# A change to a kernel

A Trainium2 kernel in raw Bass. Each change is traced through the code before it is run; then its result is given, and at the end why.

## The inputs

From the reference program:

~~~python
D_MODEL = 1024
BATCH = 1
SEQ = 512
DEPTH = 2
N_MIXERS = 2
N_MLA = (DEPTH + 1) // 2
N_HGRN = DEPTH // 2
MLA_HEADS = 8
MLA_Q_LORA = 512
MLA_KV_LORA = 256
MLA_NOPE = 128
MLA_ROPE = 64
MLA_V = 128
ROPE_BASE = 10000.0
ATTN_BLOCK = 128
HGRN_HEADS = 8
HGRN_DK = D_MODEL // HGRN_HEADS
HGRN_DV = D_MODEL // HGRN_HEADS
HGRN_CHUNK = 32
D_FF = 4 * D_MODEL
EPS = 1e-6
DEPTH_2 = 1
HEAD_DIM = 64
DSA_HEADS = 16
DSA_KV_DIM = 64
IDX_HEADS = 8
IDX_DIM = 32
DSA_TOPK = 256
NSA_HEADS = 16
NSA_KV_HEADS = 2
NSA_GROUP = NSA_HEADS // NSA_KV_HEADS
CMP_BLOCK = 32
CMP_STRIDE = 16
SEL_BLOCK = 64
SEL_TOPN = 4
WINDOW = 512
SSD_INNER = 2 * D_MODEL
SSD_HEAD_DIM = 64
SSD_HEADS = SSD_INNER // SSD_HEAD_DIM
SSD_GROUPS = 4
SSD_HPG = SSD_HEADS // SSD_GROUPS
SSD_STATE = 128
SSD_CONV_DIM = SSD_INNER + 2 * SSD_GROUPS * SSD_STATE
CONV_WIDTH = 4
SSD_CHUNK = 128
D_FF_2 = 4 * D_MODEL
Q_BLOCK = 128
NEG = -1e30
D_IN = sum(IN_SPLITS)
_drawn_inputs = setup_inputs
def setup_inputs(seed=0):
    out = dict(first_inputs(seed))
    for name, value in second_inputs(seed + 1).items():
        if name != "x":
            out[name + "_2"] = value
    return out
def setup_inputs(seed=0):
    import zlib
    import numpy as np
    out = dict(_drawn_inputs(seed))
    spreads = {}
    factors = {'hgrn_lb_logits': 8.0,
     'norm1_g_2': 6.174,
     'dsa_q_norm_2': 8.0,
     'dsa_k_norm_2': 8.0,
     'nsa_q_norm_2': 8.0,
     'nsa_k_norm_2': 8.0,
     'nsa_cmp_pos_2': 8.0,
     'ssd_conv_b_2': 8.0,
     'ssd_d_2': 8.0,
     'ssd_norm_g_2': 8.0,
     'norm2_g_2': 4.874}
    for name, (base, spread) in spreads.items():
        noise = np.random.default_rng([zlib.crc32(name.encode()), seed]).standard_normal(out[name].shape)
        drawn = base * np.exp(spread * noise) if base else spread * noise
        out[name] = jnp.asarray(drawn.astype(out[name].dtype))
    for name, factor in factors.items():
        out[name] = (out[name] * factor).astype(out[name].dtype)
    return out
~~~

## The kernel

This version passes the check below. Parts that the changes do not touch are left out, as marked.

~~~python
from contextlib import ExitStack
import numpy as np
import concourse.bass as bass
from concourse import mybir
P = 128
F32 = mybir.dt.float32
F32R = mybir.dt.float32r
I32 = mybir.dt.int32
ALU = mybir.AluOpType
ACT = mybir.ActivationFunctionType
AX_X = mybir.AxisListType.X
T = 512
D = 1024
NT = D // P
QT = T // P
RING = 4
BLK = 8
# ... lines 18 to 20 left out
TOPK = 128
# ... lines 22 to 29 left out
GRPS, HPG = 4, 8
# ... lines 31 to 45 left out
FIRST = {}
N_BLOCKS = 0
for _name, _n in COUNTS:
    FIRST[_name] = N_BLOCKS
    N_BLOCKS += _n
SPLITS = [(FIRST["mlp0_up0"], FIRST["nsa_cmp"]), (FIRST["nsa_out"], N_BLOCKS)]
def is_split(b):
    return any(lo <= b < hi for lo, hi in SPLITS)
# ... lines 54 to 114 left out
class Memory:
    def __init__(self, nc, ctx):
# ... lines 117 to 120 left out
        self.ring = sb("ring", RING, BLK * P)
# ... lines 122 to 124 left out
        self.sq = sb("sq", 2, T)
        self.ssum = sb("ssum", T)
        self.root = sb("root", 96)
        self.inv = sb("inv", 96)
        def at(name, place, *free, dt=F32):
            return nc.alloc_sbuf_tensor_at(name, [P, *free], dt, offset=START + 4 * place)
# ... lines 131 to 141 left out
        self.a_lo = at("a_lo", 28672, NT, T, dt=F32R)
# ... lines 143 to 145 left out
        tiles = lambda x: x.rearrange("p s (b t) -> p (s b) t", t=T)
        self.in_hi, self.in_lo = tiles(self.ring_hi), tiles(self.ring_lo)
        self.ps = ctx.enter_context(nc.psum_tensor("ps", [P, 8 * T], F32))
    def sem(self, name):
        if name not in self.sem_of:
            self.sem_of[name] = self.new_sem(name)
        return self.sem_of[name]
    def past(self, name, kind):
        names = list(NORMS)
        return sum(NORMS[n][KINDS.index(kind)] for n in names[:names.index(name)])
    def norm_bank(self, name):
        return self.bank(6 if name.startswith("norm_") else 7)
    def bank(self, b, rows=slice(0, P)):
        return self.ps[rows, b * T:(b + 1) * T]
    def t(self, name, n, rows=slice(0, P), at=0):
        return self.tab[rows, TABS[name] + at:TABS[name] + at + n]
    def c(self, name, k=0, rows=slice(0, P)):
        return self.col[rows, COLS[name] + k:COLS[name] + k + 1]
# ... lines 164 to 172 left out
def stream_weights(sp, M, wall, blocks):
    for u in range(RING):
        sp.dma_start(M.ring[:, u, :], wall[u]).then_inc(M.sem(f"weights_in{u}"), 16)
    def load(b, i=None):
        step = 0 if i is None else i * RING
        if is_split(b - RING):
            sp.wait_ge(M.sem("blocks_split"), step + (splits_before(b - RING) + 1))
        else:
            sp.wait_ge(M.sem("blocks_used"), step + (b - RING + 1))
        src = wall[b] if i is None else wall[bass.ds(step + b, 1), :, :].rearrange("a p n -> (a p) n")
        sp.dma_start(M.ring[:, b % RING, :], src).then_inc(M.sem(f"weights_in{b % RING}"), 16)
    edges = sorted({RING, blocks} | {e + RING for pair in SPLITS for e in pair if e + RING < blocks})
    for start, end in zip(edges, edges[1:]):
# ... lines 186 to 190 left out
        for b in range(start + turns * RING, end):
            load(b)
# ... lines 193 to 222 stand in the diff
def block_tile(M, b, j):
    return M.ring[:, b % RING, j * P:(j + 1) * P]
def wait_block(pe, M, b, i=None, step=0):
    need = 16 * (b // RING + 1)
    pe.wait_ge(M.sem(f"weights_in{b % RING}"), need if i is None else i * (16 * step // RING) + need)
def gemm_pe(pe, M, name, tiles, per_tile, rhs, unroll, banks=4, looped=True, first_wait=None):
    used, free = M.sem("blocks_used"), M.sem(f"{name}_free")
    def tile(i, u):
        pe.wait_ge(free, u + 1 if i is None else i * unroll + (u + 1))
        for blk in range(per_tile):
            b = FIRST[name] + u * per_tile + blk
            wait_block(pe, M, b, i, unroll * per_tile)
# ... lines 235 to 250 left out
    pe.matmul(out, w_hi, hi, start=start, stop=False)
    pe.matmul(out, w_hi, lo, start=False, stop=False)
    return pe.matmul(out, w_lo, hi, start=False, stop=stop)
def gemm_split_pe(pe, M, name, tiles, per_tile, hi, lo, unroll, banks=4, first_wait=None, looped=True):
    used, free = M.sem("blocks_used"), M.sem(f"{name}_free")
    def tile(i, u, wait=None):
        pe.wait_ge(free, u + 1 if i is None else i * unroll + (u + 1))
        for blk in range(per_tile):
            b = FIRST[name] + u * per_tile + blk
            wait_split(pe, M, b, i, unroll * per_tile)
# ... lines 261 to 266 left out
    for u in range(unroll if looped else tiles):
        tile(None, u, first_wait if u == 0 else None)
    if looped:
# ... lines 270 to 283 stand in the diff
                tile(i, u)
    else:
        for u in range(tiles):
            tile(None, u)
def gemm_ready(eng, M, name, tiles, banks):
    eng.wait_ge(M.sem(f"{name}_free"), banks + tiles)
def norm_act(act, M, name, src, n, dim):
    for k in range(n):
        if k >= 2:
            act.wait_ge(M.sem("norm_summed"), k - 1 + M.past(name, "summed"))
        act.activation(M.sq[:, k % 2, :], src(k), ACT.Square).then_inc(M.sem("norm_squared"), 1)
    norm_act_root(act, M, name, dim)
def norm_act_root(act, M, name, dim):
    act.wait_ge(M.sem("norm_total"), 1 + M.past(name, "total"))
    act.activation(M.root[:, 0:QT], M.norm_bank(name)[:, 0:QT], ACT.Sqrt, bias=M.eps, scale=1.0 / dim)\
       .then_inc(M.sem("norm_root"), 1)
def norm_total_pe(pe, M, bank, src, first=True, last=True):
# ... lines 301 to 309 left out
    pe.wait_ge(M.sem("norm_summed"), n + M.past(name, "summed"))
# ... lines 311 to 318 left out
        dve.wait_ge(M.sem("norm_squared"), k + 1 + M.past(name, "squared"))
        if k == 0:
            dve.tensor_copy(M.ssum[:, :], M.sq[:, 0, :]).then_inc(M.sem("norm_summed"), 1)
# ... lines 322 to 324 left out
               .then_inc(M.sem("norm_summed"), 1)
# ... lines 326 to 364 left out
def att_divide_dve(dve, M, A, V, n, base, gate=None):
# ... lines 366 to 385 left out
    for at, n_col in ((0, 512), (512, 384), (1024, 384)):
        c = act.activation(V.pt[:, at:at + n_col], M.ps[:, 3 * T + at:3 * T + at + n_col], ACT.Copy)
    c.then_inc(M.sem(f"{A}_kept"), 1)
def att_out_pe(pe, M, A, V, n, base, values, bank, rows=slice(0, P)):
# ... lines 390 to 396 left out
        p0, at = M.carve(at, 1280)
        p1, at = M.carve(at, 1280)
        self.p = [p0, p1]
        self.pt, at = M.carve(at, 1408)
        self.top, at = M.carve(at, 2, QT)
        self.ntop, at = M.carve(at, 2, QT)
        self.sum, at = M.carve(at, 2, QT)
        self.inv, at = M.carve(at, 2, QT)
        self.end = at
def tile_at(buf, t):
# ... lines 407 to 429 stand in the diff
        b = M.big
# ... lines 431 to 445 left out
def rope_angles_dve(dve, M, R):
# ... lines 447 to 451 left out
    for out, quarter in ((R.ra, 0.0), (R.rb, 0.25)):
# ... lines 453 to 462 left out
        dve.tensor_scalar(R.rest, R.rest, quarter * TURN, PI, ALU.add, ALU.min)
# ... lines 464 to 477 stand in the diff
def rope_swap_act(act, R, src):
    act.activation(R.ra, src, ACT.Copy)
# ... lines 480 to 496 left out
        b, at = FIRST["mla_rope"] + pair // 2, 4 * (pair % 2)
# ... lines 498 to 502 left out
            mm.then_inc(M.sem("blocks_used"), 1)
# ... lines 504 to 516 left out
        mm.then_inc(M.sem("blocks_used"), 1)
# ... lines 518 to 547 left out
        act.wait_ge(M.sem("blocks_used"), FIRST["mla_rope"] + pair // 2 + 1)
# ... lines 549 to 551 left out
        act.wait_ge(M.sem("blocks_used"), FIRST["mla_heads"] + h + 1)
# ... lines 553 to 567 left out
def mla_dve(dve, M, R):
# ... lines 569 to 584 left out
    for h in range(MLA_H):
# ... lines 586 to 592 stand in the diff
def split_before(name):
    names = list(SPLIT_NORMS)
    return sum(SPLIT_NORMS[n] for n in names[:names.index(name)])
def split_norm_dve(dve, M, name, src, gain, hi, lo, before=None):
    def scale(k):
# ... lines 598 to 615 left out
def split_input_dve(dve, M, name, gain, lo, before=None):
    split_norm_dve(dve, M, name, lambda k: M.h[:, k, :], gain, lambda k: M.a_hi[:, k, :], lambda k: lo[:, k, :], before)
# ... lines 618 to 624 left out
def mlp_pe(pe, M, name, norm, a_lo):
    for part in range(2):
        if part:
            gemm_ready(pe, M, f"{name}_down0", NT, 2)
        gemm_split_pe(pe, M, f"{name}_up{part}", HALF, 1, lambda k: M.a_hi[:, k, :], lambda k: a_lo[:, k, :], 4,
                      first_wait=None if part else wait_scaled(pe, M, norm))
        pe.wait_ge(M.sem(f"{name}_hidden"), HALF * (part + 1) + 2)
        gemm_split_pe(pe, M, f"{name}_down{part}", NT, 2, lambda k: M.hid_hi[:, k, :], lambda k: M.hid_lo[:, k, :],
                      2, banks=2)
# ... lines 634 to 639 stand in the diff
        return act.activation(M.sq[:, u % 2, :], M.bank(u % 4), ACT.Relu)
    gemm_out(act, M, f"{name}_up{part}", HALF, 1, 4, 4, move, given=(part == 0))
def hidden_dve(dve, M, name, part):
    if part == 0:
        dve.drain().then_inc(M.sem(f"{name}_hidden"), 2)
    else:
        dve.wait_ge(M.sem("blocks_used"), FIRST[f"{name}_up1"])
    with dve.Fori(0, HALF // 4) as i:
        for u in range(4):
            dve.wait_ge(M.sem(f"{name}_up{part}_free"), i * 4 + (u + 5))
            dve.tensor_tensor(M.ssum[:, :], M.sq[:, u % 2, :], M.sq[:, u % 2, :], ALU.mult)
# ... lines 651 to 656 stand in the diff
def mlp_act(act, M, name, norm):
    mlp_input_act(act, M, name, norm)
    down = f"{name}_down1"
    hidden_act(act, M, name, 0)
# ... lines 661 to 685 stand in the diff
    def __init__(self, M):
        b = M.big
        (self.sq, self.f, self.sg, self.v, self.k, self.logf, self.b, self.d_ref, self.d_last,
# ... lines 689 to 696 left out
        small = lambda n, k=1: M.extra[:, 3, 8 * n:8 * (n + k)]
# ... lines 698 to 705 stand in the diff
    t = [R.tmp[:, n, :] for n in range(5)]
    dve.tensor_tensor(t[0], l0, l1, ALU.max)
# ... lines 708 to 715 stand in the diff
    dve.drain()
# ... lines 717 to 727 left out
def hgrn_pe(pe, M, R):
    used = M.sem("blocks_used")
    readers = ["hg_banks_free", "hg_banks_free", "hg_v", "hg_gate_free"]
    def project(j, i, ahead, between=None):
        b = FIRST["hgrn_heads"] + 4 * ahead + j
        pe.wait_ge(M.sem("blocks_split"), i * 4 + (splits_before(b) + 1))
# ... lines 734 to 822 left out
        act.wait_ge(M.sem("blocks_used"), i * 4 + (FIRST["hgrn_heads"] + 4 * ahead + 3))
# ... lines 824 to 828 left out
        act.wait_ge(M.sem("blocks_used"), i * 4 + (FIRST["hgrn_heads"] + 4 * (ahead + 1)))
# ... lines 830 to 838 left out
        act.activation(R.e_neg, R.d_ref, ACT.Exp, scale=-1.0).then_inc(M.sem("hg_exp"), 1)
# ... lines 840 to 863 left out
def hgrn_dve(dve, M, R):
# ... lines 865 to 869 left out
    def front(i, ahead):
# ... lines 871 to 877 left out
        dve.wait_ge(M.sem("hg_logf"), i + (ahead + 1))
# ... lines 879 to 884 left out
        dve.wait_ge(M.sem("hg_exp"), i * 4 + (4 * ahead + 2))
        dve.tensor_tensor(R.q_rel, R.sq, R.e_ref, ALU.mult)
        dve.tensor_tensor(R.k_rel, R.k, R.e_neg, ALU.mult)
        dve.drain().then_inc(M.sem("hg_rel"), 1)
# ... lines 889 to 894 stand in the diff
        dve.drain().then_inc(M.sem("hg_gate_free"), 1)
    def body(i, nxt):
# ... lines 897 to 922 left out
        split_dve(dve, R.norm, tile_at(R.y_hi, i), tile_at(R.y_lo, i)).then_inc(M.sem("hg_y_split"), 1)
# ... lines 924 to 927 left out
# ... lines 928 to 934 stand in the diff
SCALE_64 = 0.125
def head_norms_pe(pe, M, name, n):
    for k in range(n):
        pe.wait_ge(M.sem("norm_squared"), k + 1 + M.past(name, "squared"))
# ... lines 939 to 941 left out
        mm.then_inc(M.sem("norm_summed"), 1)
    pe.wait_ge(M.sem("norm_inverse"), 1 + M.past(name, "inverse"))
    for k in range(n):
        if k >= 2:
            pe.wait_ge(M.sem("norm_scaled"), k - 1 + M.past(name, "scaled"))
# ... lines 947 to 951 left out
    for k, src in enumerate(srcs):
        if k >= 2:
            act.wait_ge(M.sem("norm_summed"), k - 1 + M.past(name, "summed"))
        act.activation(M.sq[:, k % 2, :], src, ACT.Square).then_inc(M.sem("norm_squared"), 1)
    n = len(srcs)
    act.wait_ge(M.sem("norm_summed"), n + M.past(name, "summed"))
# ... lines 958 to 963 left out
    for k, (src, gain) in enumerate(zip(srcs, gains)):
# ... lines 965 to 968 left out
class Pairs:
    def __init__(self, M, name, unroll, q, att, staged, kinds, y, more=None):
        self.more = more
        self.name, self.unroll, self.q, self.att, self.staged, self.kinds, self.y = \
# ... lines 973 to 981 left out
    def stage_pool(self, pool, M):
        A, per, each = self.name, len(self.units), len(self.units) // self.unroll
# ... lines 984 to 997 left out
    def pe(self, pe, M, extra=None):
        A, V, per = self.name, self.att, len(self.units)
# ... lines 1000 to 1007 left out
        def turn(i, nxt):
            for n, (u, half, kind) in enumerate(self.units):
# ... lines 1010 to 1015 left out
                first = kind == 0
                if extra and kind == 0:
                    extra(i, u, half, bank)
                    first = False
# ... lines 1020 to 1030 left out
    def act(self, act, M):
        A, V, per = self.name, self.att, len(self.units)
# ... lines 1033 to 1044 left out
    def dve(self, dve, M, gate=None):
        A, V, per = self.name, self.att, len(self.units)
# ... lines 1047 to 1066 left out
    used, blocks = M.sem("blocks_used"), 1 + per_tile
# ... lines 1068 to 1083 left out
def branch_out_act(act, M, name, per_tile, unroll):
    with act.Fori(0, NT // unroll) as i:
        for u in range(unroll):
            act.wait_ge(M.sem(f"{name}_free"), i * unroll + (u + 1))
            act.wait_ge(M.sem("blocks_used"), i * (unroll * (1 + per_tile)) + FIRST[name] + u * (1 + per_tile) + 1)
            act.activation(M.sq[:, u % 2, :], M.bank(2 * (u % 2)), ACT.Sigmoid).then_inc(M.sem("gates_ready"), 1)
def branch_out_dve(dve, M, name, per_tile, unroll, before, first=False, last=False):
    dve.drain().then_inc(M.sem(f"{name}_free"), 2)
# ... lines 1092 to 1097 stand in the diff
            m = tile_at(M.m, t)
            if first:
                dve.tensor_tensor(m, M.bank(2 * (u % 2) + 1), M.sq[:, u % 2, :], ALU.mult)
            else:
                dve.tensor_tensor(M.ssum[:, :], M.bank(2 * (u % 2) + 1), M.sq[:, u % 2, :], ALU.mult)
# ... lines 1103 to 1108 stand in the diff
    dve.wait_ge(M.sem(f"{name}_y"), PAIRS)
    for k in range(NT):
        split_dve(dve, y[:, k, :], M.hid_hi[:, k, :], M.hid_hi[:, NT + k, :]).then_inc(M.sem("y_split"), 1)
def branch_of_pairs_pe(pe, M, name, before):
    branch_out_pe(pe, M, f"{name}_out", M.hid_hi[:, 0:NT, :], M.hid_hi[:, NT:2 * NT, :], 1, 2,
                  lambda blk: pe.wait_ge(M.sem("y_split"), before + NT))
# ... lines 1115 to 1126 left out
        self.mask, at = M.carve(self.att.end, 1280)
        self.staged, at = M.carve(at, 4, T)
        self.iw, at = M.carve(at, QT, 8)
        self.best, at = M.carve(at, 8)
# ... lines 1131 to 1133 left out
    used, free = M.sem("blocks_used"), M.sem("dsa_in_free")
# ... lines 1135 to 1146 left out
    for n, src in enumerate((R.value_t, R.proj[:, 5, :])):
# ... lines 1148 to 1166 left out
        act.wait_ge(M.sem("blocks_used"), FIRST["dsa_in"] + t + 1)
# ... lines 1168 to 1199 left out
def dsa_ready_dve(dve, M, R):
    dve.memset(R.ikz, 0.0)
# ... lines 1202 to 1207 stand in the diff
        s = R.mask[:, CAUSAL_AT[i]:CAUSAL_AT[i] + S_LEN[i]]
# ... lines 1209 to 1214 left out
            n += 1
# ... lines 1216 to 1221 stand in the diff
# ... lines 1222 to 1225 left out
                   [M.c("dsa_k")] + [M.c("dsa_q")] * 8)
# ... lines 1227 to 1245 stand in the diff
assert T <= 512, "the window of 512 tokens holds all keys up to the query"
class Nsa:
# ... lines 1248 to 1262 left out
        self.masks, at = M.carve(self.att.end, 2, 1280)
        self.staged, at = M.carve(at, 2, T)
        self.pt_staged, at = M.carve(at, 2, 2 * P)
        self.vcmp, at = M.carve(at, 4, 32)
        self.vz, at = M.carve(at, QT, P)
        self.gates, at = M.carve(at, 48, QT)
        self.imp, at = M.carve(at, 8, SEL_N)
        self.z, at = M.carve(at, 8, 36)
        self.rank, at = M.carve(at, 64)
        self.gt, at = M.carve(at, 8, 64)
        self.eq, at = M.carve(at, 8, 64)
        self.scores, at = M.carve(at, 8, SEL_N)
        self.top, at = M.carve(at, 16)
        self.sum, at = M.carve(at, 16)
        self.part, at = M.carve(at, P)
# ... lines 1278 to 1280 left out
    def stage_pt(self, pool, i, u):
        for half in range(2):
            at = i * (2 * P) + (8 * P * half + u * P)
            src = self.pt_flat[:, at:at + P] if isinstance(i, int) else self.pt_flat[:, bass.ds(at, P)]
            pool.tensor_copy(self.pt_staged[:, half, u * P:(u + 1) * P], src)
def nsa_pe(pe, M, R):
    used = M.sem("blocks_used")
# ... lines 1288 to 1295 left out
                mm = pe.matmul(M.bank(4 + n)[:, 0:NCMP], block_tile(M, FIRST["nsa_cmp"] + b, 2 * j + n),
                               src[:, l, :], start=(l == 0), stop=(l == 31))
        mm.then_inc(used, 1)
    gemm_ready(pe, M, "nsa_in", 15, 4)
    for n, src in enumerate((R.vs, R.vw, R.ng)):
# ... lines 1301 to 1332 left out
def nsa_act(act, M, R):
# ... lines 1334 to 1338 left out
    act.wait_ge(M.sem("blocks_used"), FIRST["nsa_cmp"] + 8)
# ... lines 1340 to 1355 left out
    for n in range(4):
        act.wait_ge(M.sem("nsa_cmp_less_top"), n + 1)
        act.activation(R.p[:, n, :], R.p[:, n, :], ACT.Exp).then_inc(M.sem("nsa_cmp_exp"), 1)
# ... lines 1359 to 1363 left out
def nsa_dve(dve, M, R):
    dve.memset(R.kcmp, 0.0)
    dve.memset(R.vcmp, 0.0)
# ... lines 1367 to 1372 stand in the diff
        for part in range(2):
            at = COLS["cmp_pos"] + 32 * n + 16 * part
            pos = M.col[:, at:at + 16].unsqueeze(2).broadcast_to([P, 16, NCMP])
# ... lines 1376 to 1381 stand in the diff
    wide = lambda x: x.unsqueeze(2).broadcast_to([P, 16, 32])
    four = lambda x: x.unsqueeze(1).broadcast_to([P, 4, P])
# ... lines 1384 to 1394 left out
    for n in range(4):
# ... lines 1396 to 1409 left out
        part = R.part.rearrange("p (i n) -> p i n", n=32)
# ... lines 1411 to 1422 left out
    for r in range(8):
        own = R.imp[:, r, :].unsqueeze(2).broadcast_to([P, 8, 8])
        other = R.imp[:, r, :].unsqueeze(1).broadcast_to([P, 8, 8])
        square = lambda x: x.rearrange("p (a b) -> p a b", b=8)
# ... lines 1427 to 1429 left out
    dve.tensor_tensor(R.eq, R.eq, M.t("before", 64).unsqueeze(1).broadcast_to([P, 8, 64]), ALU.mult)
# ... lines 1431 to 1446 left out
        at = i * 2 + (16 * (kind + 1) + 8 * half + u)
# ... lines 1448 to 1450 left out
def input_norm_pe(pe, M, name):
    for k in range(NT):
        pe.wait_ge(M.sem("norm_squared"), k + 1 + M.past(name, "squared"))
        mm = norm_total_pe(pe, M, M.norm_bank(name), M.sq[:, k % 2, :], first=(k == 0), last=(k == NT - 1))
        mm.then_inc(M.sem("norm_summed"), 1)
# ... lines 1456 to 1468 stand in the diff
def input_norm_dve(dve, M, name, gain):
    norm_dve_root(dve, M, name)
    scale_dve(dve, M, name, lambda k: M.h[:, k, :], lambda k: M.a[:, k, :], gain, NT)
STEPS = 10
N_STATE = QT - 1
class Ssd:
    def __init__(self, M):
        tiles = [M.big[:, n, :] for n in range(16)]
        at = 0
        for _ in range(21):
# ... lines 1479 to 1481 left out
        self.conv = [take(6), take(6)]
# ... lines 1483 to 1503 left out
    used = M.sem("blocks_used")
# ... lines 1505 to 1553 left out
        bank = 6 if pair % 2 == 0 else 3
# ... lines 1555 to 1568 left out
    for n, src in enumerate((R.acum, R.dt)):
# ... lines 1570 to 1596 left out
def ssd_act(act, M, R):
    def project(g, s):
        n = STEPS * g + s + 1
        if s < 6:
            act.wait_ge(M.sem("ssd_conv"), 6 * g + s + 1)
            src = R.conv[g % 2][s]
        else:
            act.wait_ge(M.sem("blocks_used"), FIRST["ssd_in"] + n + 1)
            src = M.bank(n % 2)
# ... lines 1606 to 1610 left out
    def mix(g, s):
# ... lines 1612 to 1614 left out
        if 1 <= s <= 8:
# ... lines 1616 to 1618 left out
            act.activation(R.c_dec[e % 2], M.bank(4 + e % 2), ACT.Exp).then_inc(M.sem("ssd_exp_c"), 1)
            act.activation(R.decay[e % 2], R.decay[e % 2], ACT.Exp).then_inc(M.sem("ssd_decay"), 1)
    def squares(s):
        for k in ssd_squares(s):
            act.wait_ge(M.sem("ssd_y"), k + 1)
            if k >= 2:
# ... lines 1625 to 1632 stand in the diff
    for n, dst in enumerate((R.acol, R.dtc)):
        act.activation(dst, M.bank(2 + n).rearrange("p (c x) -> p c x", c=QT)[:, :, 0:32], ACT.Copy)
    act.drain().then_inc(M.sem("ssd_dt_kept"), 1)
    project(0, 2)
# ... lines 1637 to 1643 stand in the diff
    for g in range(GRPS):
        for s in range(STEPS):
# ... lines 1646 to 1662 left out
def ssd_dve(dve, M, R):
    dve.drain().then_inc(M.sem("ssd_free"), 2)
    r32 = slice(0, 32)
    def project(g, s):
        n = STEPS * g + s + 1
        if s < 6:
            dve.wait_ge(M.sem("blocks_used"), FIRST["ssd_in"] + n + 1)
            tile = 4 * g + s if s < 4 else (16 + g if s == 4 else 20 + g)
            w = [M.c("conv_w", 24 * k + tile) for k in range(4)]
            out, src = R.conv[g % 2][s], M.bank(n % 2)
            dve.tensor_scalar(out, src, w[3], M.c("conv_b", tile), ALU.mult, ALU.add)
            dve.drain()
            for back in (1, 2, 3):
                dve.scalar_tensor_tensor(out=out[:, back:T], in0=src[:, 0:T - back], scalar=w[3 - back],
                                         in1=out[:, back:T], op0=ALU.mult, op1=ALU.add)
# ... lines 1678 to 1688 stand in the diff
    def states(g):
# ... lines 1690 to 1727 left out
    def sums(s):
        for k in ssd_squares(s):
            dve.wait_ge(M.sem("norm_squared"), k + 1 + M.past("ssd_norm", "squared"))
# ... lines 1731 to 1734 left out
            dve.drain().then_inc(M.sem("norm_summed"), 1)
# ... lines 1736 to 1746 left out
    dve.memset(R.dt, 0.0)
# ... lines 1748 to 1756 stand in the diff
    dve.drain()
# ... lines 1758 to 1779 left out
    dve.wait_ge(M.sem("ssd_last"), 1)
# ... lines 1781 to 1787 stand in the diff
        for s in range(STEPS):
# ... lines 1789 to 1801 left out
    def scale():
        split_norm_dve(dve, M, "ssd_norm", lambda k: R.y[:, k, :], lambda k: M.c("ssd_norm", k),
                       lambda k: M.hid_lo[:, k, :], lambda k: M.hid_hi[:, k, :])
# ... lines 1805 to 1816 stand in the diff
            x = R.conv[g % 2][s]
            pool.tensor_tensor(x, x, R.sig[n % 2], ALU.mult).then_inc(M.sem("ssd_x"), 1)
    def mix(g, s):
# ... lines 1820 to 1828 left out
        if 1 <= s <= 8:
            e = s - 1
            pool.wait_ge(M.sem("ssd_exp_c"), 8 * g + e + 1)
# ... lines 1832 to 1838 stand in the diff
        for s in range(STEPS):
            if s != 1:
                mix(g, s)
            if g + 1 < GRPS:
# ... lines 1843 to 1859 stand in the diff
    mlp_input_act(act, M, "ff", "norm_5")
    for part in range(2):
# ... lines 1862 to 1877 stand in the diff
        dsa = Dsa(M)
# ... lines 1879 to 1882 left out
        def _(sp):
# ... lines 1884 to 1890 left out
        def _(pool):
# ... lines 1892 to 1909 stand in the diff
        @block.tensor
        def _(pe):
# ... lines 1912 to 1926 left out
        def _(act):
# ... lines 1928 to 1943 left out
        def _(dve):
            dve.wait_ge(M.sem("inputs_in"), 64)
# ... lines 1946 to 1951 stand in the diff
            norm_dve_root(dve, M, "norm_2")
            split_input_dve(dve, M, "norm_2", lambda k: M.c("gains", 32 + k), M.a_lo)
# ... lines 1954 to 1969 left out
def lay_weights(v):
    wall = np.zeros((N_BLOCKS, P, BLK * P), np.float32)
    def put(name, tiles):
        n = dict(COUNTS)[name]
        tiles = np.asarray(tiles)
# ... lines 1975 to 1977 left out
    def put_mlp(name, up, down):
        up, down = pack(up).reshape(2, -1, P, P), pack(down).reshape(NT, 2, -1, P, P)
        for part in range(2):
# ... lines 1981 to 2078 left out
~~~

## The check

Each version is built for the chip and then run in the instruction-level simulator with its race detector on. The run must end, and the outputs must be finite and agree with the reference within bounds. A version can fail by a data race, a semaphore race, a deadlock, NaN or inf, wrong values, a read of memory that it has not written, or a refusal by the build. The simulator fills memory that was never written with NaN and refuses most reads of bytes that still belong to an earlier tile.

## Change 1, to the kernel above

~~~diff
--- before.py
+++ after.py
@@ -193,30 +193,38 @@
     for u in range(RING):
         sp.wait_ge(M.sem(f"weights_in{u}"), 16 * len(range(u, blocks, RING)))
 def split_slot(M, b):
-    if b < FIRST["dsa_in"]:
+    if b < FIRST["dsa_in"] or b >= FIRST["ff_up0"]:
         return M.ring_hi[:, b % RING, :], M.ring_lo[:, b % RING, :], RING
     return M.ring2_hi[:, b % 2, :], M.ring2_lo[:, b % 2, :], 2
-def split_block(pool, M, b, i=None, step=0, fresh=False):
-    ones = M.t("ones", P).unsqueeze(1).broadcast_to([P, BLK, P])
-    tiles = lambda x: x.rearrange("p (k c) -> p k c", c=P)
-    hi, lo, slots = split_slot(M, b)
-    wait_block(pool, M, b, i, step)
+def load_high(pool, M, b, i=None, step=0, fresh=False):
+    hi, _, slots = split_slot(M, b)
+    at = 0 if i is None else i * step
     if not fresh:
-        pool.wait_ge(M.sem("blocks_used"), (0 if i is None else i * step) + (b - slots + 1))
-    pool.tensor_tensor(tiles(hi), tiles(M.ring[:, b % RING, :]), ones, ALU.mult)
-    pool.drain()
-    pool.tensor_tensor(lo, M.ring[:, b % RING, :], hi.bitcast(F32), ALU.subtract)
-    pool.drain().then_inc(M.sem("blocks_split"), 1)
-def split_weights(pool, M, lo, hi):
+        pool.wait_ge(M.sem("blocks_used"), at + (b - slots + 1))
+    src = wall_block(M, b, i, step)
+    pool.dma_start(hi, src).then_inc(M.sem(f"high_in{b % RING}"), 16)
+def wall_block(M, b, i, step):
+    if i is None:
+        return M.wall[b]
+    return M.wall[bass.ds(i * step + b, 1), :, :].rearrange("a p n -> (a p) n")
+def high_count(b):
+    return sum(is_split(n) for n in range(b % RING, b + 1, RING))
+def high_weights(pool, M, lo, hi):
     turns = (hi - lo) // RING
     if turns > 1:
         with pool.Fori(0, turns) as i:
             for u in range(RING):
-                split_block(pool, M, lo + u, i, RING)
+                load_high(pool, M, lo + u, i, RING)
     else:
         turns = 0
     for b in range(lo + turns * RING, hi):
-        split_block(pool, M, b)
+        load_high(pool, M, b)
+def rest_block(dve, M, b, i=None, step=0):
+    hi, lo, _ = split_slot(M, b)
+    wait_block(dve, M, b, i, step)
+    need = 16 * high_count(b)
+    dve.wait_ge(M.sem(f"high_in{b % RING}"), need if i is None else i * (16 * step // RING) + need)
+    dve.tensor_tensor(lo, M.ring[:, b % RING, :], hi.bitcast(F32), ALU.subtract).then_inc(M.sem("blocks_split"), 1)
 def wait_split(pe, M, b, i=None, step=0):
     count = splits_before(b) + 1
     pe.wait_ge(M.sem("blocks_split"), count if i is None else i * step + count)
@@ -270,14 +278,20 @@
         with pe.Fori(1, tiles // unroll) as i:
             for u in range(unroll):
                 tile(i, u)
-def gemm_out(eng, M, name, tiles, per_tile, unroll, banks, move, looped=True, given=False):
+def gemm_out(eng, M, name, tiles, per_tile, unroll, banks, move, looped=True, given=False, ahead=None):
     used, free = M.sem("blocks_used"), M.sem(f"{name}_free")
     if not given:
         eng.drain().then_inc(free, banks)
     def tile(i, u):
-        done = FIRST[name] + (u + 1) * per_tile
+        first = FIRST[name] + u * per_tile
+        done = first + per_tile
+        for blk in range(per_tile - 1):
+            if ahead:
+                ahead(first + blk, i, unroll * per_tile)
         eng.wait_ge(used, done if i is None else i * (unroll * per_tile) + done)
         move(u if i is None else i * unroll + u, u).then_inc(free, 1)
+        if ahead:
+            ahead(done - 1, i, unroll * per_tile)
     if looped:
         with eng.Fori(0, tiles // unroll) as i:
             for u in range(unroll):
@@ -407,23 +421,24 @@
     if isinstance(t, int):
         return buf[:, t, :]
     return buf[:, bass.ds(t, 1), :].rearrange("p a b -> p (a b)")
-def to_m_act(act, M, name, per_tile, unroll, banks):
+def to_m_act(act, M, name, per_tile, unroll, banks, ahead=None):
     squared, summed = M.sem("norm_squared"), M.sem("norm_summed")
     def move(t, u):
         act.wait_ge(summed, t + (1 + M.past(name, "summed")))
         act.activation(M.sq[:, u % 2, :], M.bank(u % banks), ACT.Square).then_inc(squared, 1)
         return act.activation(tile_at(M.m, t), M.bank(u % banks), ACT.Copy)
-    gemm_out(act, M, name, NT, per_tile, unroll, banks, move)
+    gemm_out(act, M, name, NT, per_tile, unroll, banks, move, looped=False, ahead=ahead)
     norm_act_root(act, M, name, D)
-def to_m_dve(dve, M, name):
+def to_m_dve(dve, M, name, ahead=None):
     squared, summed = M.sem("norm_squared"), M.sem("norm_summed")
     dve.memset(M.ssum[:, :], 0.0)
     dve.drain().then_inc(summed, 2)
-    with dve.Fori(0, NT // 2) as i:
-        for u in range(2):
-            dve.wait_ge(squared, i * 2 + (u + 1) + M.past(name, "squared"))
-            dve.tensor_tensor(M.ssum[:, :], M.ssum[:, :], M.sq[:, u, :], ALU.add)
-            dve.drain().then_inc(summed, 1)
+    for t in range(NT):
+        dve.wait_ge(squared, t + 1 + M.past(name, "squared"))
+        dve.tensor_tensor(M.ssum[:, :], M.ssum[:, :], M.sq[:, t % 2, :], ALU.add)
+        dve.drain().then_inc(summed, 1)
+        if ahead:
+            ahead(FIRST[name] + t, None, 0)
     norm_dve_root(dve, M, name)
 class Mla:
     def __init__(self, M):
@@ -464,14 +479,19 @@
         dve.drain()
         dve.tensor_scalar(out, R.rest, -PI, None, ALU.max)
         dve.drain()
-    dve.nop().then_inc(M.sem("rope_angles"), 1)
+    dve.nop().then_inc(M.sem("small_ready"), 1)
 def rope_tables_act(act, M, R):
-    act.wait_ge(M.sem("rope_angles"), 1)
+    act.wait_ge(M.sem("small_ready"), 1)
     act.activation(R.sin, R.ra, ACT.Sin)
     act.activation(R.cos, R.rb, ACT.Sin)
-    act.drain().then_inc(M.sem("rope_waves"), 1)
+    act.drain().then_inc(M.sem("small_done"), 1)
+def mla_ahead(eng, M, split):
+    def ahead(b, i, step):
+        if b >= FIRST["mla_o"] + 5:
+            split(eng, M, b + 3)
+    return ahead
 def rope_sign_dve(dve, M, R):
-    dve.wait_ge(M.sem("rope_waves"), 1)
+    dve.wait_ge(M.sem("small_done"), 1)
     dve.tensor_scalar(R.sin, R.sin, M.c("sign"), None, ALU.mult)
     dve.memset(R.krz, 0.0)
     dve.drain()
@@ -586,7 +606,7 @@
         att_divide_dve(dve, M, "mla", R.att, h, 0)
         if h + 1 < MLA_H:
             att_mask_dve(dve, M, "mla", R.att, h + 1, 0, mask, MLA_SCALE)
-    to_m_dve(dve, M, "mla_o")
+    to_m_dve(dve, M, "mla_o", mla_ahead(dve, M, rest_block))
     add_norm_dve(dve, M, "mla_o", lambda k: M.c("gains", 8 + k))
 HALF = 16
 SPLIT_NORMS = {"norm_1": 8, "norm_2": 8, "norm_3": 8, "norm_4": 8, "ssd_norm": 16, "norm_5": 8}
@@ -634,6 +654,8 @@
 def mlp_norm_pe(pe, M, name, norm, a_lo):
     input_norm_pe(pe, M, norm)
     mlp_pe(pe, M, name, norm, a_lo)
+def rest_ahead(dve, M):
+    return lambda b, i, step: rest_block(dve, M, b + split_slot(M, b)[2], i, step)
 def hidden_act(act, M, name, part):
     def move(t, u):
         act.wait_ge(M.sem(f"{name}_hidden"), t + (HALF * part + 1))
@@ -651,6 +673,7 @@
             dve.drain()
             split_dve(dve, M.ssum[:, :], tile_at(M.hid_hi, i * 4 + u), tile_at(M.hid_lo, i * 4 + u))\
                 .then_inc(M.sem(f"{name}_hidden"), 1)
+            rest_block(dve, M, FIRST[f"{name}_up{part}"] + u + RING, i, 4)
 def mlp_input_act(act, M, name, norm):
     act.drain().then_inc(M.sem(f"{name}_up0_free"), 4)
     split_input_act(act, M, norm)
@@ -661,25 +684,45 @@
     gemm_out(act, M, f"{name}_down0", NT, 2, 2, 2,
              lambda t, u: act.activation(tile_at(M.m, t), M.bank(u % 2), ACT.Copy))
     hidden_act(act, M, name, 1)
-    with act.Fori(0, NT // 2) as i:
+    def square(i, u):
+        act.wait_ge(M.sem(f"{down}_free"), u + 3 if i is None else i * 2 + (u + 3))
+        act.activation(M.sq[:, u % 2, :], tile_at(M.m, u if i is None else i * 2 + u), ACT.Square)\
+           .then_inc(M.sem("norm_squared"), 1)
+    with act.Fori(0, NT // 2 - 1) as i:
         for u in range(2):
-            act.wait_ge(M.sem(f"{down}_free"), i * 2 + (u + 3))
-            act.activation(M.sq[:, u, :], tile_at(M.m, i * 2 + u), ACT.Square).then_inc(M.sem("norm_squared"), 1)
+            square(i, u)
+    for u in (NT - 2, NT - 1):
+        square(None, u)
     norm_act_root(act, M, f"{name}_down", D)
 def mlp_dve(dve, M, name, gain):
     down = f"{name}_down1"
     hidden_dve(dve, M, name, 0)
+    with dve.Fori(0, HALF // 4) as i:
+        for u in range(4):
+            rest_block(dve, M, FIRST[f"{name}_down0"] + u + RING, i, 4)
     hidden_dve(dve, M, name, 1)
     dve.memset(M.ssum[:, :], 0.0)
     dve.drain().then_inc(M.sem(f"{down}_free"), 2)
-    with dve.Fori(0, NT // 2) as i:
+    def add(i, u):
+        at = lambda n, per: n if i is None else i * per + n
+        dve.wait_ge(M.sem("blocks_used"), at(FIRST[down] + 2 * (u + 1), 4))
+        m = tile_at(M.m, at(u, 2))
+        dve.tensor_tensor(m, m, M.bank(u % 2), ALU.add).then_inc(M.sem(f"{down}_free"), 1)
+        dve.wait_ge(M.sem("norm_squared"), at(u + 1 + M.past(f"{name}_down", "squared"), 2))
+        dve.tensor_tensor(M.ssum[:, :], M.ssum[:, :], M.sq[:, u % 2, :], ALU.add)
+        dve.drain().then_inc(M.sem("norm_summed"), 1)
+    with dve.Fori(0, NT // 2 - 1) as i:
         for u in range(2):
-            dve.wait_ge(M.sem("blocks_used"), i * 4 + (FIRST[down] + 2 * (u + 1)))
-            m = tile_at(M.m, i * 2 + u)
-            dve.tensor_tensor(m, m, M.bank(u), ALU.add).then_inc(M.sem(f"{down}_free"), 1)
-            dve.wait_ge(M.sem("norm_squared"), i * 2 + (u + 1) + M.past(f"{name}_down", "squared"))
-            dve.tensor_tensor(M.ssum[:, :], M.ssum[:, :], M.sq[:, u, :], ALU.add)
-            dve.drain().then_inc(M.sem("norm_summed"), 1)
+            for blk in range(2):
+                rest_block(dve, M, FIRST[down] + 2 * u + blk + RING, i, 4)
+            add(i, u)
+    for u in (NT - 2, NT - 1):
+        if name == "mlp0":
+            for blk in range(2):
+                rest_block(dve, M, FIRST[down] + 2 * u + blk + RING)
+        else:
+            rest_block(dve, M, FIRST["dsa_in"] + u - (NT - 2))
+        add(None, u)
     norm_dve_root(dve, M, f"{name}_down")
     add_norm_dve(dve, M, f"{name}_down", gain)
 class Hgrn:
@@ -698,8 +741,8 @@
         self.lb, self.one_lb = small(0), small(1)
         self.tmp = small(2, 5).rearrange("p (n c) -> p n c", c=8)
 def hgrn_bounds_act(act, M, R):
-    act.wait_ge(M.sem("hg_logits"), 1)
-    act.activation(R.tmp[:, 1:3, :], R.tmp[:, 1:3, :], ACT.Exp).then_inc(M.sem("hg_logits_exp"), 1)
+    act.wait_ge(M.sem("small_ready"), 2)
+    act.activation(R.tmp[:, 1:3, :], R.tmp[:, 1:3, :], ACT.Exp).then_inc(M.sem("small_done"), 1)
 def hgrn_bounds_dve(dve, M, R):
     l0 = M.col[:, COLS["lb"]:COLS["lb"] + 8]
     l1 = M.col[:, COLS["lb"] + 8:COLS["lb"] + 16]
@@ -708,8 +751,8 @@
     dve.drain()
     dve.tensor_tensor(t[1], l0, t[0], ALU.subtract)
     dve.tensor_tensor(t[2], l1, t[0], ALU.subtract)
-    dve.drain().then_inc(M.sem("hg_logits"), 1)
-    dve.wait_ge(M.sem("hg_logits_exp"), 1)
+    dve.drain().then_inc(M.sem("small_ready"), 1)
+    dve.wait_ge(M.sem("small_done"), 2)
     dve.tensor_tensor(t[3], t[1], t[2], ALU.add)
     dve.drain()
     dve.reciprocal(t[4], t[3])
@@ -889,6 +932,8 @@
         dve.wait_ge(M.sem("hg_exp"), i * 4 + (4 * ahead + 4))
         dve.tensor_tensor(R.k_dec, R.k, R.e_last, ALU.mult)
         dve.drain().then_inc(M.sem("hg_dec"), 1)
+        for j in range(4):
+            rest_block(dve, M, FIRST["hgrn_heads"] + 4 * (ahead + 1) + j, None if isinstance(i, int) else i, 4)
     def front_rest():
         dve.tensor_tensor(R.q_dec, R.sq, R.e_b, ALU.mult)
         dve.tensor_tensor(R.gate, R.sg, M.bank(3), ALU.mult)
@@ -928,7 +973,7 @@
     with dve.Fori(0, 7) as i:
         body(i, True)
     body(7, False)
-    to_m_dve(dve, M, "hgrn_o")
+    to_m_dve(dve, M, "hgrn_o", rest_ahead(dve, M))
     add_norm_dve(dve, M, "hgrn_o", lambda k: M.c("gains", 40 + k))
 LOWER, UPPER = slice(0, 64), slice(64, P)
 HALVES = (LOWER, UPPER)
@@ -1092,6 +1137,8 @@
     before()
     with dve.Fori(0, NT // unroll) as i:
         for u in range(unroll):
+            for blk in range(per_tile):
+                rest_block(dve, M, FIRST[name] + u * (1 + per_tile) + blk + 2, i, unroll * (1 + per_tile))
             dve.wait_ge(M.sem("gates_ready"), i * unroll + (u + 1 + NT * BRANCHES.index(name)))
             dve.wait_ge(M.sem("blocks_used"), i * (unroll * (1 + per_tile)) + FIRST[name] + (u + 1) * (1 + per_tile))
             t = i * unroll + u
@@ -1103,6 +1150,7 @@
                 dve.drain()
                 dve.tensor_tensor(m, m, M.ssum[:, :], ALU.add)
             dve.drain().then_inc(M.sem(f"{name}_free"), 1)
+            rest_block(dve, M, FIRST[name] + u * (1 + per_tile) + per_tile + 2, i, unroll * (1 + per_tile))
             if last:
                 split_dve(dve, m, tile_at(M.in_hi, t), tile_at(M.in_lo, t)).then_inc(M.sem("mix_split"), 1)
 def split_y_dve(dve, M, name, y):
@@ -1202,6 +1250,8 @@
     dve.tensor_copy(R.mask[:, 0:P], M.t("causal", P))
     dve.drain().then_inc(M.sem("zeroed"), 1)
 def dsa_dve(dve, M, R):
+    for t in range(6):
+        rest_block(dve, M, FIRST["dsa_in"] + t + 2)
     dve.wait_ge(M.sem("dsa_iw"), 1)
     n = 0
     for i in range(1, QT):
@@ -1216,6 +1266,9 @@
     for i in range(1, QT):
         s = R.mask[:, CAUSAL_AT[i]:CAUSAL_AT[i] + S_LEN[i]]
         for r in range(TOPK // 8):
+            n = TOPK // 8 * (i - 1) + r
+            if n % 4 == 0 and n // 4 < 8:
+                rest_block(dve, M, FIRST["dsa_in"] + 8 + n // 4)
             dve.max(R.best, s)
             dve.drain()
             dve.match_replace(s, R.best, s, TAKEN)
@@ -1227,19 +1280,17 @@
     R.pairs.dve(dve, M)
     branch_out_dve(dve, M, "dsa_out", 1, 2, lambda: split_y_dve(dve, M, "dsa", R.y), first=True)
 def dsa_pool(pool, M, R):
-    first = FIRST["dsa_in"]
-    pool.wait_ge(M.sem("mlp1_hidden"), 2 * HALF + 2)
     pool.wait_ge(M.sem("blocks_used"), FIRST["mlp1_down1"])
-    for b in range(2):
-        split_block(pool, M, first + b, fresh=True)
+    for k in range(2):
+        load_high(pool, M, FIRST["dsa_in"] + k, fresh=True)
     rows = M.residual.rearrange("(k p) t -> p k t", p=P)
     for n in range(2):
         tiles = slice(4 * n, 4 * n + 4)
         pool.wait_ge(M.sem("norm_added"), 4 * n + 4 + M.past("mlp1_down", "added"))
         pool.dma_start(rows[:, tiles, :], M.h[:, tiles, :]).then_inc(M.sem(f"residual_out{n}"), 16)
-    split_weights(pool, M, first + 2, FIRST["dsa_out"])
+    high_weights(pool, M, FIRST["dsa_in"] + 2, FIRST["dsa_out"] + 2)
     pairs_pool(pool, M, R.pairs, "dsa_norm", 9)
-    split_weights(pool, M, FIRST["dsa_out"], FIRST["nsa_in"])
+    high_weights(pool, M, FIRST["dsa_out"] + 2, FIRST["nsa_in"])
 def pairs_pool(pool, M, pairs, normed, n):
     pool.wait_ge(M.sem("norm_scaled"), n + M.past(normed, "scaled"))
     pairs.stage_pool(pool, M)
@@ -1367,6 +1418,8 @@
     dve.memset(R.vz, 0.0)
     dve.memset(R.z, 0.0)
     dve.drain().then_inc(M.sem("zeroed"), 1)
+    for t in range(13):
+        rest_block(dve, M, FIRST["nsa_in"] + t + 2)
     dve.wait_ge(M.sem("nsa_in_free"), 4 + 2)
     for n, (src, dst) in enumerate(((R.kc, R.kin), (R.vc, R.vin))):
         tok = src.rearrange("p (n l) -> p l n", l=16)
@@ -1376,6 +1429,8 @@
             dve.tensor_tensor(dst[:, 16 * part:16 * part + 16, :], tok[:, :, part:part + NCMP], pos, ALU.add)
     dve.drain().then_inc(M.sem("nsa_windows"), 1)
     dve.wait_ge(M.sem("nsa_turned_kept"), 1)
+    for k in range(2):
+        rest_block(dve, M, FIRST["nsa_out"] + k)
     head_norms_dve(dve, M, "nsa_norm", [R.kcmp, R.ks, R.kw] + [R.q[:, k, :] for k in range(8)],
                    [M.c("nsa_k", k) for k in range(3)] + [M.c("nsa_q")] * 8)
     rows16 = lambda x: x.rearrange("p (g n) -> p g n", n=32)
@@ -1456,13 +1511,15 @@
     norm_root_pe(pe, M, name)
 def wait_scaled(pe, M, name):
     return lambda k: pe.wait_ge(M.sem("norm_scaled"), k + 1 + M.past(name, "scaled"))
-def input_norm_act(act, M, name, after):
+def input_norm_act(act, M, name, after, fill=None):
     for k in range(NT):
         if after:
             act.wait_ge(M.sem("norm_added"), k + 1 + M.past(after, "added"))
         if k >= 2:
             act.wait_ge(M.sem("norm_summed"), k - 1 + M.past(name, "summed"))
         act.activation(M.sq[:, k % 2, :], M.h[:, k, :], ACT.Square).then_inc(M.sem("norm_squared"), 1)
+    if fill:
+        fill()
     act.wait_ge(M.sem("norm_summed"), NT + M.past(name, "summed"))
     act.activation(M.root[:, 0:QT], M.norm_bank(name)[:, 0:QT], ACT.Sqrt, bias=M.eps, scale=1.0 / D)\
        .then_inc(M.sem("norm_root"), 1)
@@ -1625,8 +1682,8 @@
                 act.wait_ge(M.sem("norm_summed"), k - 1 + M.past("ssd_norm", "summed"))
             act.activation(M.sq[:, k % 2, :], R.y[:, k, :], ACT.Square).then_inc(M.sem("norm_squared"), 1)
     act.activation(R.a[0:32, 0:1], M.c("a_log", rows=slice(0, 32)), ACT.Exp).then_inc(M.sem("ssd_a"), 1)
-    act.wait_ge(M.sem("ssd_abs"), 1)
-    act.activation(R.conv[1][1][0:32, :], R.conv[1][1][0:32, :], ACT.Exp, scale=-1.0).then_inc(M.sem("ssd_abs_exp"), 1)
+    act.wait_ge(M.sem("small_ready"), 3)
+    act.activation(R.conv[1][1][0:32, :], R.conv[1][1][0:32, :], ACT.Exp, scale=-1.0).then_inc(M.sem("small_done"), 1)
     project(0, 0)
     project(0, 1)
     act.wait_ge(M.sem("ssd_dt_turned"), 1)
@@ -1637,7 +1694,7 @@
     act.wait_ge(M.sem("ssd_last"), 1)
     act.activation(R.chunk_decay.rearrange("p c h -> p (c h)"), M.bank(4)[:, 0:P], ACT.Exp)\
        .then_inc(M.sem("ssd_chunk_decay"), 1)
-    act.wait_ge(M.sem("ssd_to_end_log"), 1)
+    act.wait_ge(M.sem("small_ready"), 4)
     act.activation(R.to_end, R.to_end, ACT.Exp).then_inc(M.sem("ssd_to_end"), 1)
     for s in range(3, STEPS):
         project(0, s)
@@ -1678,11 +1735,13 @@
                 dve.drain()
             dve.nop().then_inc(M.sem("ssd_conv"), 1)
             dve.nop().then_inc(M.sem("ssd_free"), 1)
+            rest_block(dve, M, FIRST["ssd_in"] + n + 2)
         else:
             dve.wait_ge(M.sem("ssd_sig"), n)
             dve.tensor_tensor(R.gate[g % 2][s - 6], M.bank(n % 2), R.sig[n % 2], ALU.mult)
             dve.drain().then_inc(M.sem("ssd_gate"), 1)
             dve.nop().then_inc(M.sem("ssd_free"), 1)
+            rest_block(dve, M, FIRST["ssd_in"] + n + 2)
     heads = lambda x: x.rearrange("p (h d) -> p h d", d=64)
     def by_head(x, c, g):
         return x[:, c, 8 * g:8 * g + 8].unsqueeze(2).broadcast_to([P, 8, 64])
@@ -1748,9 +1807,10 @@
     dve.wait_ge(M.sem("blocks_used"), FIRST["ssd_in"] + 1)
     dve.tensor_scalar(xa, M.bank(0, r32), M.c("dt_bias", rows=r32), None, ALU.add)
     dve.drain().then_inc(M.sem("ssd_free"), 1)
+    rest_block(dve, M, FIRST["ssd_in"] + 2)
     dve.scalar_tensor_tensor(out=ab, in0=xa, scalar=-1.0, in1=xa, op0=ALU.mult, op1=ALU.max)
-    dve.drain().then_inc(M.sem("ssd_abs"), 1)
-    dve.wait_ge(M.sem("ssd_abs_exp"), 1)
+    dve.drain().then_inc(M.sem("small_ready"), 1)
+    dve.wait_ge(M.sem("small_done"), 3)
     dve.tensor_scalar(t_, ab, 2.0, None, ALU.add)
     dve.drain()
     dve.reciprocal(s_, t_)
@@ -1781,7 +1841,7 @@
     flat = lambda x: x.rearrange("p c h -> p (c h)")
     dve.wait_ge(M.sem("ssd_chunk_decay"), 1)
     dve.tensor_tensor(flat(R.to_end), M.bank(4)[:, 0:P], flat(R.acol), ALU.subtract)
-    dve.drain().then_inc(M.sem("ssd_to_end_log"), 1)
+    dve.drain().then_inc(M.sem("small_ready"), 1)
     for s in range(3, STEPS):
         project(0, s)
     for g in range(GRPS):
@@ -1805,12 +1865,10 @@
     branch_out_dve(dve, M, "ssd_out", 2, 4, scale, last=True)
 def ssd_pool(pool, M, R):
     heads = lambda x: x.rearrange("p (h d) -> p h d", d=64)
-    def split(n):
-        split_block(pool, M, FIRST["ssd_in"] + n)
     def project(g, s):
         n = STEPS * g + s + 3
-        if n <= STEPS * GRPS:
-            split(n)
+        if n <= STEPS * GRPS + 2:
+            load_high(pool, M, FIRST["ssd_in"] + n)
         if s < 6:
             n = STEPS * g + s + 1
             pool.wait_ge(M.sem("ssd_sig"), n)
@@ -1832,7 +1890,7 @@
             pool.tensor_tensor(R.c_dec[e % 2], R.c_dec[e % 2], R.conv[g % 2][5], ALU.mult)\
                 .then_inc(M.sem("ssd_c_dec"), 1)
     for n in range(3):
-        split(n)
+        load_high(pool, M, FIRST["ssd_in"] + n)
     for s in range(STEPS):
         project(0, s)
     for g in range(GRPS):
@@ -1843,17 +1901,17 @@
                 project(g + 1, s)
             if s == 1:
                 mix(g, s)
-    split_weights(pool, M, FIRST["ssd_out"], FIRST["mix_out"])
-def to_h_dve(dve, M, name, per_tile, unroll, banks):
+    high_weights(pool, M, FIRST["ssd_out"] + 2, FIRST["mix_out"])
+def to_h_dve(dve, M, name, per_tile, unroll, banks, looped=True, ahead=None):
     def move(t, u):
         h = tile_at(M.h, t)
         return dve.tensor_tensor(h, h, M.bank(u % banks), ALU.add)
-    gemm_out(dve, M, name, NT, per_tile, unroll, banks, move)
+    gemm_out(dve, M, name, NT, per_tile, unroll, banks, move, looped=looped, ahead=ahead)
 def tail_pe(pe, M):
     pe.wait_ge(M.sem("ssd_out_free"), NT + 2)
     pe.wait_ge(M.sem("mix_split"), NT)
     gemm_split_pe(pe, M, "mix_out", NT, 1, lambda k: M.in_hi[:, k, :], lambda k: M.in_lo[:, k, :], 4)
-    mlp_norm_pe(pe, M, "ff", "norm_5", M.in_lo)
+    mlp_norm_pe(pe, M, "ff", "norm_5", M.a_lo)
 def tail_act(act, M):
     gemm_ready(act, M, "mix_out", NT, 4)
     input_norm_act(act, M, "norm_5", None)
@@ -1862,16 +1920,26 @@
         hidden_act(act, M, "ff", part)
 def tail_dve(dve, M):
     dve.wait_ge(M.sem("residual_in"), 16)
-    to_h_dve(dve, M, "mix_out", 1, 4, 4)
+    def ahead(b, i, step):
+        if b + 2 < FIRST["ff_up0"]:
+            rest_block(dve, M, b + 2)
+    to_h_dve(dve, M, "mix_out", 1, 4, 4, looped=False, ahead=ahead)
+    for k in range(RING):
+        rest_block(dve, M, FIRST["ff_up0"] + k)
     norm_dve_root(dve, M, "norm_5")
-    split_input_dve(dve, M, "norm_5", lambda k: M.c("norm2", k), M.in_lo)
-    for part in range(2):
-        hidden_dve(dve, M, "ff", part)
-        to_h_dve(dve, M, f"ff_down{part}", 2, 2, 2)
+    split_input_dve(dve, M, "norm_5", lambda k: M.c("norm2", k), M.a_lo)
+    hidden_dve(dve, M, "ff", 0)
+    to_h_dve(dve, M, "ff_down0", 2, 2, 2, ahead=rest_ahead(dve, M))
+    hidden_dve(dve, M, "ff", 1)
+    def ahead(b, i, step):
+        if b + RING < N_BLOCKS:
+            rest_block(dve, M, b + RING)
+    to_h_dve(dve, M, "ff_down1", 2, 2, 2, looped=False, ahead=ahead)
 def program(nc, wall, cols, tabs, pos, x, out, residual):
     with ExitStack() as ctx:
         M = Memory(nc, ctx)
         M.residual = residual
+        M.wall = wall
         M.eps = EPS
         mla = Mla(M)
         hgrn = Hgrn(M)
@@ -1892,18 +1960,22 @@
             pool.wait_ge(M.sem("inputs_in"), 64)
             pool.wait_ge(M.sem("mla_y_free"), MLA_H)
             for b in range(RING):
-                split_block(pool, M, FIRST["mlp0_up0"] + b, fresh=True)
-            split_weights(pool, M, FIRST["mlp0_up0"] + RING, FIRST["dsa_in"])
+                load_high(pool, M, FIRST["mlp0_up0"] + b, fresh=True)
+            high_weights(pool, M, FIRST["mlp0_up0"] + RING, FIRST["dsa_in"])
             dsa_pool(pool, M, dsa)
-            split_weights(pool, M, FIRST["nsa_in"], FIRST["nsa_cmp"])
+            high_weights(pool, M, FIRST["nsa_in"], FIRST["nsa_cmp"])
             pool.wait_ge(M.sem("nsa_cmp_kept"), 4)
             pairs_pool(pool, M, nsa.pairs, "nsa_norm", 11)
-            split_weights(pool, M, FIRST["nsa_out"], FIRST["ssd_in"])
+            high_weights(pool, M, FIRST["nsa_out"], FIRST["ssd_in"])
             ssd_pool(pool, M, ssd)
             pool.wait_ge(M.sem("blocks_used"), FIRST["mix_out"] - 2)
             pool.dma_start(M.h[:, :, :], residual.rearrange("(k p) t -> p k t", p=P))\
                 .then_inc(M.sem("residual_in"), 16)
-            split_weights(pool, M, FIRST["mix_out"], N_BLOCKS)
+            high_weights(pool, M, FIRST["mix_out"], FIRST["ff_up0"])
+            pool.wait_ge(M.sem("blocks_used"), FIRST["ff_up0"])
+            for k in range(RING):
+                load_high(pool, M, FIRST["ff_up0"] + k, fresh=True)
+            high_weights(pool, M, FIRST["ff_up0"] + RING, N_BLOCKS)
             pool.wait_ge(M.sem("ff_down1_free"), NT + 2)
             pool.dma_start(out.rearrange("(k p) t -> p k t", p=P), M.h[:, :, :]).then_inc(M.sem("out_done"), 16)
             pool.wait_ge(M.sem("out_done"), 16)
@@ -1946,6 +2018,7 @@
             input_norm_dve(dve, M, "norm_0", lambda k: M.c("gains", k))
             rope_angles_dve(dve, M, mla)
             mla_dve(dve, M, mla)
+            rest_block(dve, M, FIRST["mlp0_up0"] + 3)
             norm_dve_root(dve, M, "norm_1")
             split_input_dve(dve, M, "norm_1", lambda k: M.c("gains", 16 + k), M.a_lo)
             mlp_dve(dve, M, "mlp0", lambda k: M.c("gains", 24 + k))
~~~

### Trace

1. The hunks, in order.
- `split_block` on Pool becomes `load_high` (Pool DMA of `wall` into `hi`, new semaphores `high_in0..3`) plus `rest_block` (DVE subtract into `lo`, increments `blocks_split`). `split_slot` sends ff blocks to the 4-slot ring.
- `gemm_out`, `to_m_act`, `to_m_dve`: `ahead` hook, loops unrolled.
- `rope_angles`, `rope_waves`, `hg_logits`, `ssd_abs` and others merge into `small_ready` and `small_done`.
- `mla_dve`, `hidden_dve`, `mlp_dve`, `hgrn_dve`, `branch_out_dve`, `dsa_dve`, `nsa_dve`, `ssd_dve`, `tail_dve`: `rest_block` calls.
- `dsa_pool`: the `mlp1_hidden` wait goes; high loads run to `dsa_out + 2` before `pairs_pool`.
- `ssd_pool`: loads two blocks further. ff uses `a_lo`. Pool main: splits become high loads; four fresh loads for ff.

2. Is the new DMA legal? `pool.dma_start(hi, src)` writes the rounded view, since `hi.bitcast(F32)` is needed to read it as F32. The Trainium skill (DMA: Bandwidth & Descriptors) says a float32r destination always casts and that a cast belongs to the GpSimd path. Pool issues it, so the engine is right. Then `lo = ring - hi` gives the remainder as before.

3. Merged semaphores. `small_ready`: DVE increments at rope (1), hgrn bounds (2), ssd abs (3), ssd to_end (4). ACT waits 1, 2, 3, 4. `small_done`: ACT gives 1, 2, 3; DVE waits 1, 2, 3. Each increment comes from one engine, and each exchange precedes the next. The counts close.

4. First split blocks. `mla_o` has one block per tile, eight tiles. `mla_ahead` acts at b = +5, +6, +7 and calls block b+3, that is `mlp0_up0` +0, +1, +2; `program` adds +3. Pool's fresh loads of these four wait only for `inputs_in` and `mla_y_free`, and nothing from these DVE calls. Blocks +0..+3 land in ring slots whose earlier blocks `mla_o` +4..+7 are used by then. Closed.

5. MLP counts. In `hidden_dve`, i = 0, u = 0 makes `up+4`; i = 3, u = 3 makes `up+19`, the fourth block of the down part. The high load of `up+4+t` waits for block `up+t` to be used, which the hidden tile t already implies. `down0` gives +4..+19. `down1` loop, i = 0..2: tile 0 makes +4, +5; tile 5 makes +14, +15. The tail for mlp0 makes +16..+19, the first hgrn blocks; for mlp1 it makes `dsa_in` +0, +1. PE tile u needs `add(u-2)`, and the rest before `add(u)` needs only tile u used. No cycle.

6. Semaphore value in loops: `i * (16 * step // RING)` is 16 for step 4 and 48 for step 12, which matches one or three loads per residue. `high_count` skips the unsplit blocks between `nsa_cmp` and `nsa_out`. Closed.

7. Can two loads be in flight on one `high_in`? A non-fresh 4-slot load of b waits for block b-4 used, so its DMA is over. The fresh pair at `dsa_in` differs: `pool.wait_ge(M.sem("blocks_used"), FIRST["mlp1_down1"])` is already met. The last Pool load before it, block `dsa_in-1`, needed `blocks_used >= dsa_in-4`, so block `dsa_in-5` is used but `dsa_in-4` need not be. PE uses `dsa_in-5` (tile 5) after `add(3)`, and the rest of down1 block 12 (`dsa_in-4`) comes only before `add(4)`. So the DMA of `dsa_in-4` may still run when `dsa_in` is issued on the same semaphore. The skill's DMA page warns that such increments mix. That is a possible semaphore race, dependent on timing and on how the detector sees one queue. The removed `mlp1_hidden` wait is implied, since block `dsa_in-5` is in down1 and PE waited for the full hidden count.

8. DSA. DVE makes `dsa_in` +2..+7, then eight more in the top-k rounds: n = 0, 4, ..., 28 give +8..+15. Pool loads up to `dsa_out + 2` before `pairs_pool`, so loads needed by early DVE calls do not stand behind Pool's wait on `dsa_norm`. `branch_out_dve` then runs two ahead: 16 blocks end at `nsa_in` +0, +1. The 13 in `nsa_dve` make +2..+14, all 15 of `nsa_in`. The `dsa_in` count is left out, but `dsa_out+0, +1` fits +14, +15.

9. NSA. After `nsa_turned_kept`, DVE runs
`for k in range(2): rest_block(dve, M, FIRST["nsa_out"] + k)`
and only then `head_norms_dve(dve, M, "nsa_norm", [R.kcmp, R.ks, R.kw] + 8 q)`, 11 sources. Who loads `nsa_out + 0`? Pool's order is
`high_weights(nsa_in, nsa_cmp)`; `wait nsa_cmp_kept 4`; `pairs_pool(pool, M, nsa.pairs, "nsa_norm", 11)`; `high_weights(nsa_out, ssd_in)`.
The first call stops before `nsa_cmp`, so the `nsa_out` loads come only from the last.

10. `pairs_pool` begins with `pool.wait_ge(M.sem("norm_scaled"), n + M.past(normed, "scaled"))`, with n = 11: all 11 scalings of `nsa_norm`. Which engine gives them? The scaling loop takes `zip(srcs, gains)`, and of the head-norm calls it is the DVE one that carries gains, 3 + 8 = 11 of them. The loop's increment line is left out, but the count equals Pool's 11.

11. Could the DVE wait be met by older increments? `need = 16 * high_count(nsa_out)` counts the load of `nsa_out` itself. Every earlier load on that residue gives 16 less in total, and later loads come from Pool after its own wait. So DVE stands at `high_in`, Pool cannot get past `norm_scaled`, and DVE cannot reach the scalings. PE in turn waits in the norm for `norm_inverse` or later results. The cycle holds on every schedule. In the old order Pool split `nsa_out` after the pairs and DVE had no such wait.

12. The rest. ssd: block +2, then n+2 for n = 1..40 gives +3..+42; Pool loads up to n = 42, then `ssd_out + 2` on. `ssd_out`, 24 blocks, ends at `mix_out` +0, +1. `mix_out` stops below `ff_up0`; then four ff blocks after Pool's wait for `ff_up0` used. `ff_down1` stops at `N_BLOCKS`. These counts agree. The hgrn interleaving with PE stands partly in left-out lines.

13. Ranking. The crossing at `nsa_out` is certain: Pool loads it after a wait that only DVE's later code satisfies, and DVE waits for the load first. The shared `high_in` at `dsa_in` lies earlier but is only possible. The forecast is a hang in the NSA part, with a semaphore race as the alternative.

Verdict before the run: it deadlocks (chance of passing: 3 in 100).

### Result

The version failed with a semaphore race.

~~~text
SemaphoreRace: Pool (I-333) increments semaphore 108:high_in1 from 672 to 688 and is not ordered after DVE (I-13148)'s wait for it >= 672, which can be met by Pool (I-301) (incremented it to 672) and also by this update: on hardware the wait may pass after either.
~~~

## Trying a fix

Step 7 found it: Pool's fresh load I-333 takes `high_in1` to 688 while DVE's wait for 672 is open. Pool must first see blocks `dsa_in-4` and `dsa_in-3` used. Steps 9 to 11 give a second fault, mended too: `nsa_out+0, +1` must load before Pool's norm-dependent waits.

~~~diff
--- before.py
+++ after.py
@@ -1281,5 +1281,5 @@
     branch_out_dve(dve, M, "dsa_out", 1, 2, lambda: split_y_dve(dve, M, "dsa", R.y), first=True)
 def dsa_pool(pool, M, R):
-    pool.wait_ge(M.sem("blocks_used"), FIRST["mlp1_down1"])
+    pool.wait_ge(M.sem("blocks_used"), FIRST["dsa_in"] - 2)
     for k in range(2):
         load_high(pool, M, FIRST["dsa_in"] + k, fresh=True)
@@ -1965,7 +1965,8 @@
             dsa_pool(pool, M, dsa)
             high_weights(pool, M, FIRST["nsa_in"], FIRST["nsa_cmp"])
+            high_weights(pool, M, FIRST["nsa_out"], FIRST["nsa_out"] + 2)
             pool.wait_ge(M.sem("nsa_cmp_kept"), 4)
             pairs_pool(pool, M, nsa.pairs, "nsa_norm", 11)
-            high_weights(pool, M, FIRST["nsa_out"], FIRST["ssd_in"])
+            high_weights(pool, M, FIRST["nsa_out"] + 2, FIRST["ssd_in"])
             ssd_pool(pool, M, ssd)
             pool.wait_ge(M.sem("blocks_used"), FIRST["mix_out"] - 2)
~~~

PE uses `dsa_in-3` only after DVE passed its `high_in1` wait for `dsa_in-4` and its `high_in2` wait for `dsa_in-3`, so both fresh loads are ordered. PE reaches that block after `add(4)`, before any DVE wait for `dsa_in`, so no cycle arises. The two `nsa_out` loads need only the compression blocks used, which precedes the norms. The risk is `ring2_hi` overlapping NSA buffers in left-out lines, or another fault hidden behind these. A pass is more likely than not. Chance of passing: 69 in 100.

The patched version passed the check.

The pass confirms the new wait and the new place of the `nsa_out` loads together; no run tested either alone, and the patched version was not run on a chip. The race is cured by real order. For `dsa_in+0` that is one block more than needed: `FIRST["dsa_in"] - 3` would do. "while DVE's wait for 672 is open" should read "may be open". That `nsa_cmp_kept` is among the "norm-dependent waits" is a guess at left-out lines.

## Why change 1 failed

A later increment that could meet a wait must be ordered after that wait, or after the increments that it counted. Before the change Pool split these blocks itself and no `high_in` semaphore existed.

A chip could be harmed too: the Trainium skill's DMA page says two DMAs in flight on one semaphore can fill a wait before the first has landed, so `hi` could be read stale (not run).

For `nsa_out`, a load that an engine awaits must not stand behind a wait that only this engine's later code meets.

The trace in hindsight. Step 7 reached the faulty pair of places, but left it as "a possible semaphore race, dependent on timing and on how the detector sees one queue". Step 13 then ranked it below the hang with "is only possible". That was the error. It was assumed that a race must show itself in a particular run. The detector asks whether an order exists, and step 7 had already shown that the Pool wait gives none. The site also comes before the NSA part in Pool's program.

The second fault, steps 9 to 11, was traced consistently, but it rests on a left-out line: that DVE's scaling loop is what increments `norm_scaled`. No run shows that hang, because the failing run ended with the race. The patched version removes it too: it adds `high_weights(pool, M, FIRST["nsa_out"], FIRST["nsa_out"] + 2)` before Pool's wait for `nsa_cmp_kept` and before `pairs_pool`.

To carry over. When loads rotate over shared completion semaphores and one load skips the usual slot wait, check that the previous load's waiter on that same semaphore has provably passed, or that the previous load has provably completed. If no such order exists, rank it as a certain finding of the race detector, ahead of a hang later in the program.
